# A change to a kernel

A Trainium2 kernel in Tile for eight cores. Each change is traced through the code before it is run; then its result is given, and at the end why.

## The inputs

From the reference program:

~~~python
D_MODEL = 1024
BATCH = 1
SEQ = 256
DEPTH = 1
HEAD_DIM = 64
NSA_HEADS = 8
NSA_KV_GROUPS = 2
NSA_HPG = NSA_HEADS // NSA_KV_GROUPS
NSA_WIDTH = NSA_HEADS * HEAD_DIM
NSA_KV_COLS = NSA_KV_GROUPS * HEAD_DIM
FOX_HEADS = 8
FOX_WIDTH = FOX_HEADS * HEAD_DIM
CMP_BLOCK = 32
CMP_STRIDE = 16
CMP_HIDDEN = 256
SEL_BLOCK = 64
SEL_TOPN = 16
SEL_Q_BLOCK = 32
WINDOW = 512
Q_BLOCK = 128
N_EXPERTS = 32
TOP_K = 4
D_FF = D_MODEL
SWIGLU_LIMIT = 7.0
SWIGLU_ALPHA = 1.702
RMS_EPS = 1e-6
NEG_INF = -1e30
FORCED_SCORE = 1e9
S1 = NSA_WIDTH
S2 = S1 + 6 * NSA_KV_COLS
S3 = S2 + 3 * NSA_HEADS
S4 = S3 + 3 * FOX_WIDTH
S5 = S4 + FOX_HEADS
D_IN = S5 + 2 * D_MODEL
kernel_name = 'hybrid_nsa_fox_moe_block'
~~~

The reference program's inputs, by name, type and shape, before any split over the cores:

~~~text
x: bfloat16 [1, 256, 1024]
g_attn: bfloat16 [1, 1024]
w_in: bfloat16 [1, 1024, 4896]
qn_nsa: bfloat16 [1, 64]
kn_cmp: bfloat16 [1, 64]
kn_sel: bfloat16 [1, 64]
kn_win: bfloat16 [1, 64]
pos_cmp_k: bfloat16 [1, 32, 64]
w_ck1: bfloat16 [1, 2048, 256]
b_ck1: bfloat16 [1, 256]
w_ck2: bfloat16 [1, 256, 64]
b_ck2: bfloat16 [1, 64]
pos_cmp_v: bfloat16 [1, 32, 64]
w_cv1: bfloat16 [1, 2048, 256]
b_cv1: bfloat16 [1, 256]
w_cv2: bfloat16 [1, 256, 64]
b_cv2: bfloat16 [1, 64]
b_nsa_gate: bfloat16 [1, 24]
qn_fox: bfloat16 [1, 64]
kn_fox: bfloat16 [1, 64]
b_forget: bfloat16 [1, 8]
w_up_nsa: bfloat16 [1, 512, 1024]
w_up_fox: bfloat16 [1, 512, 1024]
b_merge: bfloat16 [1, 2048]
w_out: bfloat16 [1, 1024, 1024]
g_mlp: bfloat16 [1, 1024]
w_router: bfloat16 [1, 1024, 32]
b_router: bfloat16 [1, 32]
w_e_gate: bfloat16 [1, 32, 1024, 1024]
b_e_gate: bfloat16 [1, 32, 1024]
w_e_up: bfloat16 [1, 32, 1024, 1024]
b_e_up: bfloat16 [1, 32, 1024]
w_e_down: bfloat16 [1, 32, 1024, 1024]
b_e_down: bfloat16 [1, 32, 1024]
~~~

## The kernel

This version passes the check below.

~~~python
import contextlib
import numpy as np
import ml_dtypes
from concourse import bass, mybir
BF = mybir.dt.bfloat16
F32 = mybir.dt.float32
F16 = mybir.dt.float16
ALU = mybir.AluOpType
ACT = mybir.ActivationFunctionType
AX = mybir.AxisListType
FOUR = ("core_b", "hbm")
ALL8 = ("core_a", "core_b", "hbm")
GROUPS = [list(range(8))]
D, T, H, DH = 1024, 256, 8, 64
NE, LE = 32, 4
CAP = 64
S1, S2, S3, S4, S5 = 512, 1280, 1304, 2840, 2848
NEG = -1e30
NW1 = 8
NW2 = 6
PACE = 4
NCMP = 15
W = [2, 4, 3, 4]
FILL = [6, 5, 2]
KW = [6, 16, 8, 6, 2, 0]
NTAB = 384 + 2 * NCMP
def input_shard_spec():
    e = (None, ALL8, None, None)
    return {
        "w_e_gate": e,
        "w_e_up": e,
        "w_e_down": e,
        "b_e_gate": (None, ALL8, None),
        "b_e_up": (None, ALL8, None),
        "b_e_down": (None, ALL8, None),
        "w_router": (None, ALL8, None),
        "w_ck1": (None, None, FOUR),
        "w_cv1": (None, None, FOUR),
        "b_ck1": (None, FOUR),
        "b_cv1": (None, FOUR),
        "w_ck2": (None, FOUR, None),
        "w_cv2": (None, FOUR, None),
        "w_up_nsa": (None, None, ALL8),
        "w_up_fox": (None, None, ALL8),
        "w_out": (None, None, ALL8),
    }
def _head_rows():
    rows = np.zeros((H, 128, H + 3), np.float32)
    for h in range(H):
        rows[h, :, h] = 1.0
        rows[h, :, H] = 2.0 ** (-(h + 1.0))
        rows[h, :, H + 1] = (h + 1) % 2
        rows[h, :, H + 2] = h % 2
    return rows.astype(ml_dtypes.bfloat16)
def kernel(tc, ins, outs):
    nc = tc.nc
    I = {k: v[0] for k, v in ins.items()}
    out = outs[0][0]
    x, w_in = I["x"], I["w_in"]
    tabs = nc.inline_tensor(_head_rows(), name="head_rows")
    pid_sp = nc.sync.partition_id()
    grp_sp = pid_sp // 4
    st = contextlib.ExitStack()
    with st:
        cst = st.enter_context(tc.sbuf_pool(name="cst", bufs=1))
        ps = st.enter_context(tc.psum_pool(name="ps", bufs=1))
        wpool = st.enter_context(tc.sbuf_pool(name="wexp", bufs=NW1))
        pa_stack = contextlib.ExitStack()
        pap = pa_stack.enter_context(tc.sbuf_pool(name="pa", bufs=1))
        KEEP = {"identb", "uub", "onesb", "sel12", "ball", "xeT", "sel", "selT", "ws", "iota", "rs2", "col", "hot", "xs", "mg", "oT", "yT", "at", "wup", "wo",
                "x1", "h2", "oall", "yall", "aall", "xcT", "gwc", "brf", "plog", "plall", "mhalf", "mone", "call", "cpart"}
        def P(shape, dtype, tag, bufs=4):
            return ps.tile(shape, dtype, name=tag, tag=tag, bufs=bufs)
        def S(shape, dtype, name, tag=None):
            return (cst if name in KEEP else pap).tile(shape, dtype, name=name, tag=tag or name)
        V, A, G, PE = nc.vector, nc.scalar, nc.gpsimd, nc.tensor
        rows = S([19, 128], BF, "rows")
        ball = S([128, D], BF, "ball")
        onesf = S([128, 128], F32, "onesf")
        identf = S([128, 128], F32, "identf")
        mhalf = S([128, 8], F32, "mhalf")
        V.memset(onesf[:], 1.0)
        mone = S([128, 2], F32, "mone")
        V.memset(mone[:], -1.0)
        V.memset(mhalf[:], -0.5)
        V.memset(rows[:], 0.0)
        G.affine_select(identf[:], onesf[:], [[1, 128]], ALU.is_equal, 0.0, base=0, channel_multiplier=-1)
        Q = nc.sync
        def wcols(dst, col, n):
            Q.dma_start(out=dst, in_=w_in[:, bass.ds(col, n)].rearrange("(k p) f -> p k f", p=128))
        def row8(nm):
            return I[nm].rearrange("(k p) -> k p", p=128)
        xs = S([128, 2, D], BF, "xs")
        rowg = S([1, D], BF, "rowg")
        wA = S([128, 8, 320], BF, "wA")
        gcols = S([128, 32], BF, "gcols")
        gall = S([128, 8, 32], BF, "gall")
        wC = S([128, 8, 32], BF, "wC")
        wM = S([128, 8, 256], BF, "wM")
        gb = S([128, 32], BF, "gb")
        hotb = S([128, 11], BF, "hotb")
        pos = S([16, 128], BF, "pos")
        w1 = S([128, 16, 64], BF, "w1")
        w2 = S([128, 64], BF, "w2")
        b2 = S([16, 2, 64], BF, "b2")
        wup = S([128, 8, 128], BF, "wup")
        wo = S([128, 8, 128], BF, "wo")
        wr = S([128, 32], BF, "wr")
        brt = S([128, 32], BF, "brt")
        def load(dst, src):
            Q.dma_start(out=dst, in_=src)
        G.dma_start(out=gb[:, 0:24], in_=I["b_nsa_gate"].unsqueeze(0).broadcast_to([128, 24]))
        G.dma_start(out=gb[:, 24:32], in_=I["b_forget"].unsqueeze(0).broadcast_to([128, 8]))
        small = []
        for i, (nm0, nm1) in enumerate([("qn_nsa", "qn_fox"), ("kn_sel", "kn_fox"), ("kn_win", None), ("kn_cmp", None)]):
            small.append((rows[i : i + 1, 0:64], I[nm0].unsqueeze(0)))
            if nm1:
                small.append((rows[i : i + 1, 64:128], I[nm1].unsqueeze(0)))
        small.append((rows[10:18, :], row8("g_mlp")))
        late = [
            (b2[:, 0, :], I["b_ck2"].unsqueeze(0).broadcast_to([16, 64])),
            (b2[:, 1, :], I["b_cv2"].unsqueeze(0).broadcast_to([16, 64])),
            (wr[:], I["w_router"]),
            (brt[:], I["b_router"].unsqueeze(0).broadcast_to([128, 32])),
        ]
        order_a = contextlib.ExitStack()
        order_b = contextlib.ExitStack()
        order_b.enter_context(tc.manual_schedule(engines={mybir.EngineType.PE}))
        order_a.enter_context(tc.manual_schedule(engines=set(mybir.ALL_ENGINES) - {mybir.EngineType.PE}))
        load(xs[:, 0, :], x[0:128, :])
        load(rowg[:], I["g_attn"].unsqueeze(0))
        first = S([1, 1], F32, "first")
        A.activation(first[:], onesf[0:1, 0:1], ACT.Square)
        A.dma_start(out=xs[:, 1, :], in_=x[128:256, :])
        A.dma_start(out=wo[:], in_=I["w_out"].rearrange("(p k) c -> p k c", k=8))
        A.dma_start(out=wup[64:128], in_=I["w_up_fox"].rearrange("(p k) c -> p k c", k=8))
        wcols(wC[:], pid_sp * 32 + S1, 32)
        load(gcols[:, 0:24], w_in[bass.ds(pid_sp * 128, 128), S2:S3])
        load(gcols[:, 24:32], w_in[bass.ds(pid_sp * 128, 128), S4:S5])
        for dst, src in [
            (0, pid_sp * 64),
            (64, pid_sp * 64 + S3),
            (128, pid_sp * 64 + (S3 + 512)),
            (192, (pid_sp % 4) * 128 + grp_sp * 64 + (S1 + 256)),
            (256, pid_sp * 64 + (S3 + 1024)),
        ]:
            wcols(wA[:, :, dst : dst + 64], src, 64)
            if dst == 64:
                load(hotb[:], tabs[bass.ds(pid_sp, 1)].rearrange("o p f -> (o p) f"))
        def compression(a):
            load(pos[:], I[f"pos_cmp_{a}"].rearrange("(j r) d -> j (r d)", r=2))
            load(w1[:], I[f"w_c{a}1"].rearrange("(j p) m -> p j m", p=128))
            load(rows[4:5, :].rearrange("o (r d) -> o r d", r=2), I[f"b_c{a}1"].unsqueeze(0).unsqueeze(0).broadcast_to([1, 2, 64]))
            for r in range(2):
                load(w2[64 * r : 64 * r + 64], I[f"w_c{a}2"])
        with tc.If(pid_sp < 4) as is_k:
            compression("k")
        with is_k.Else():
            compression("v")
        wcols(wM[:, :, 0:128], pid_sp * 128 + S5, 128)
        load(rows[8:10, :], I["b_merge"].rearrange("(j n p) -> n j p", j=2, p=128)[bass.ds(pid_sp, 1)].rearrange("o j p -> (o j) p"))
        load(rows[18:19, :], row8("g_mlp")[bass.ds(pid_sp, 1)])
        wcols(wM[:, :, 128:256], pid_sp * 128 + (S5 + D), 128)
        load(wup[0:64], I["w_up_nsa"].rearrange("(p k) c -> p k c", k=8))
        stages = [(0, "w_e_gate"), (0, "w_e_up"), (1, "w_e_gate"), (0, "w_e_down"), (1, "w_e_up"), (1, "w_e_down")]
        order = [(pr, nm, c) for pr, nm in stages for c in range(2)]
        recent = []
        wts = {}
        def prefetch(n, pool):
            for pr, nm, c in order[len(wts) // 2 : len(wts) // 2 + n]:
                for q in range(2):
                    wts[2 * pr + q, nm, c] = pool.tile([128, 8, 512], BF, name="wexp", tag="wexp")
                for h in range(2):
                    hs, ds = slice(h * 256, (h + 1) * 256), slice(c * 512 + h * 256, c * 512 + (h + 1) * 256)
                    for kh in range(2):
                        for q in range(2):
                            d = nc.sync.dma_start(
                                out=wts[2 * pr + q, nm, c][:, kh * 4 : kh * 4 + 4, hs],
                                in_=I[nm][2 * pr + q][kh * 512 : (kh + 1) * 512, ds].rearrange("(k p) f -> p k f", p=128),
                            )
                            pace = PACE if len(recent) < 88 else 2 * PACE
                            if len(recent) >= pace:
                                tc.add_manual_dep(
                                    d.ins,
                                    recent[-pace].ins.name,
                                    mybir.DependencyInfo(mybir.DependencyClass.Sync, mybir.DependencyReason.DATA),
                                    reason="pace the prefetch",
                                )
                            recent.append(d)
        prefetch(NW1 // 2, wpool)
        def bcast(dst, src, pattern, view=None):
            with tc.collective(replica_groups=GROUPS, shared_outs=[dst[:]], sems=1) as cc:
                (recv,) = cc.sems
                inc = cc.remote_dma_broadcast_einops(dst[:], src[:] if view is None else view, remote_sem=recv, **pattern)
                cc.wait_inc(recv, inc, acquire=[dst[:]])
        def rsqrt(dst, src, scale, eps):
            np_, n = dst.shape
            V.tensor_scalar(dst, src, scale, eps, ALU.mult, ALU.add)
            G.tensor_tensor(dst, dst, mhalf[0:np_, 0:n], ALU.pow)
        TT = [slice(0, 128), slice(128, 256)]
        Lo, Hi = slice(0, 64), slice(64, 128)
        uu = S([128, 384], F32, "uu")
        iota = S([128, 128], F32, "iota")
        ctab = S([128, 384], BF, "ctab")
        tab = S([128, NTAB], BF, "tab")
        tabf = S([128, NTAB], F32, "tabf")
        slope = S([128, 1], F32, "slope")
        sel12 = S([128, 12, CAP], BF, "sel12")
        score_blocks = [(0, 128, 1, 0), (128, 256, 1, -128), (384, NCMP, 16, 31), (384 + NCMP, NCMP, 16, 31 - 128)]
        def constants_0():
            G.memset(ctab[:], 0.0)
            for lo, n, step, base in score_blocks:
                G.iota(tabf[:, lo : lo + n], [[step, n]], base=base, channel_multiplier=-1, allow_small_or_imprecise_dtypes=True)
            G.affine_select(ctab[:, 0:128], ctab[:, 0:128], [[-1, 128]], ALU.is_ge, NEG, base=0, channel_multiplier=1)
            G.affine_select(ctab[:, 128:384], ctab[:, 128:384], [[-1, 256]], ALU.is_ge, NEG, base=128, channel_multiplier=1)
        def constants_1():
            G.memset(uu[:], 1.0)
            G.affine_select(uu[:], uu[:], [[1, 384]], ALU.is_ge, 0.0, base=-128, channel_multiplier=-1)
            G.iota(iota[:], [[1, 128]], base=0, channel_multiplier=0, allow_small_or_imprecise_dtypes=True)
        def constants_2():
            G.tensor_copy(slope[:], hotb[:, 8:9])
            G.tensor_scalar(tab[:], tabf[:], slope[:], None, ALU.mult)
            for lo, n, step, base in score_blocks:
                G.affine_select(tab[:, lo : lo + n], tab[:, lo : lo + n], [[-step, n]], ALU.is_ge, NEG, base=-base, channel_multiplier=1)
            for dst, src in late[0:2]:
                G.dma_start(out=dst, in_=src)
        def constants_3():
            G.memset(ball[:], 0.0)
            G.memset(sel12[:], 1.0)
            G.affine_select(sel12[:], sel12[:], [[1, 12], [0, CAP]], ALU.is_equal, 0.0, base=0, channel_multiplier=-1)
        pid_v = nc.vector.partition_id()
        identb = S([128, 128], BF, "identb")
        identh = S([128, 128], F16, "identh")
        onesb = S([128, 128], BF, "onesb")
        wide = S([128, 512], BF, "wide")
        V.memset(onesb[:], 1.0)
        V.memset(wide[:], 0.0)
        def warm(pt, n):
            for _ in range(n):
                PE.matmul(pt[:, 0:512], onesb[:], wide[:], start=True, stop=True)
        V.tensor_copy(identh[:], identf[:])
        V.tensor_copy(identb[:], identf[:])
        junk = S([128, D], BF, "junk")
        ss = S([128, 2], F32, "ss")
        rs = S([128, 2], F32, "rs")
        hn = S([128, 2, D], F16, "hn")
        hT = S([128, 8, T], F16, "hT")
        pgn = [P([128, 512], F32, "mm") for _ in range(2)]
        warm(pgn[0], W[0])
        for c in range(2):
            PE.matmul(pgn[c][:], onesb[0:1, :], rowg[:, c * 512 : (c + 1) * 512], start=True, stop=True)
        spare = P([128, 512], F32, "sm")
        warm(spare, W[1])
        for t in range(2):
            A.activation(junk[:], xs[:, t, :], ACT.Square, accum_out=ss[:, t : t + 1])
        constants_0()
        gates_in = contextlib.ExitStack()
        cc_g = gates_in.enter_context(tc.collective(replica_groups=GROUPS, shared_outs=[gall[:]], sems=1))
        for t in range(2):
            rsqrt(rs[:, t : t + 1], ss[:, t : t + 1], 1.0 / D, 1e-6)
            for c in range(2):
                V.scalar_tensor_tensor(hn[:, t, c * 512 : (c + 1) * 512], xs[:, t, c * 512 : (c + 1) * 512], rs[:, t : t + 1], pgn[c][:], ALU.mult, ALU.mult)
            if t == 0:
                constants_1()
            else:
                inc_g = cc_g.remote_dma_broadcast_einops(gall[:], gcols[:], remote_sem=cc_g.sems[0], repeat="R p f -> S p R f")
                cc_g.wait_inc(cc_g.sems[0], inc_g, acquire=[gall[:]])
                gates_in.close()
                for dst, src in small:
                    G.dma_start(out=dst, in_=src)
            ptx = P([128, 8, 128], F16, "mm")
            for k in range(8):
                PE.transpose(ptx[:, k, :], hn[:, t, k * 128 : (k + 1) * 128], identh[:])
            warm(spare, W[2 + t])
            if t == 0:
                A.copy(hT[:, :, TT[t]], ptx[:])
            else:
                A.copy(hT[:, 0:4, TT[t]], ptx[:, 0:4, :])
                V.tensor_copy(hT[:, 4:8, TT[t]], ptx[:, 4:8, :])
        ga = S([128, 2, 4, 8], F32, "ga")
        gbf = S([128, 32], F32, "gbf")
        hot = S([128, 8], F32, "hot")
        pg = P([128, 2, 32], F32, "sm")
        pk = P([128, 2, 128], F32, "mm")
        call = S([16, 8, 128], F32, "call")
        kvall = S([128, 8, 2, 64], F16, "kvall")
        cown = S([32, T], F16, "cown")
        call_c = S([32, 8, T], F16, "call_c")
        cg = S([32, 4, T], F16, "cg")
        shift = S([32, 96], F16, "shift")
        V.memset(shift[:], 0.0)
        V.tensor_copy(shift[:, 32:64], identf[0:32, 0:32])
        shares = contextlib.ExitStack()
        cc_s = shares.enter_context(tc.collective(replica_groups=GROUPS, shared_outs=[call_c[:], kvall[:], call[:]], sems=3))
        def own_columns():
            pown = P([32, T], F32, "mm")
            for k in range(8):
                PE.matmul(pown[:], wC[:, k, :], hT[:, k, :], start=(k == 0), stop=(k == 7))
            A.copy(cown[:], pown[:])
            inc = cc_s.remote_dma_broadcast_einops(call_c[:], cown[:], remote_sem=cc_s.sems[2], repeat="R p f -> S p R f")
            cc_s.wait_inc(cc_s.sems[2], inc, acquire=[call_c[:]])
        def kv_products():
            for j in range(2):
                for r in range(2):
                    for h in range(2):
                        PE.matmul(
                            pk[64 * r : 64 * r + 64, j, :],
                            shift[:, 32 - 32 * h : 96 - 32 * h],
                            cg[:, 2 * j + h].rearrange("p (i r) -> p r i", r=2)[:, r],
                            start=(h == 0),
                            stop=(h == 1),
                        )
        def gate_products(t):
            for k in range(8):
                PE.matmul(pg[:, t, :], hT[:, k, TT[t]], gall[:, k, :], start=(k == 0), stop=(k == 7))
        own_columns()
        constants_2()
        gate_products(0)
        gate_products(1)
        V.tensor_copy(gbf[:], gb[:])
        V.tensor_copy(hot[:], hotb[:, 0:8])
        gz = S([128, 2, 4], F32, "gz")
        for t in range(2):
            V.tensor_tensor(ga[:, t].rearrange("p j h -> p (j h)"), pg[:, t, :], gbf[:], ALU.add)
            V.tensor_tensor(ga[:, t], ga[:, t], hot[:].unsqueeze(1).broadcast_to([128, 4, 8]), ALU.mult)
        V.tensor_reduce(gz[:], ga[:], AX.X, ALU.add)
        lf = S([128, 2], F32, "lf")
        lfa = S([128, 2], F32, "lfa")
        fz = gz[:, :, 3]
        V.tensor_scalar(lfa[:], fz, -1.0, None, ALU.mult)
        V.tensor_tensor(lfa[:], lfa[:], fz, ALU.min)
        V.tensor_scalar(lf[:], fz, 0.0, None, ALU.min)
        gate = S([128, 2, 3], F32, "gate")
        posT = S([128, 16], F32, "posT")
        pq = P([128, 16], BF, "sm")
        PE.transpose(pq[:], pos[:], identb[0:16, 0:16])
        V.tensor_copy(posT[:], pq[:])
        blk = S([128, 2, 16, NCMP], F16, "blk")
        def blocks(r):
            pr = slice(64 * r, 64 * r + 64)
            src = pk[pr].rearrange("p j (c l) -> p j l c", c=16)
            for half in range(2):
                ls = slice(8 * half, 8 * half + 8)
                V.tensor_tensor(
                    blk[pr, :, ls, :],
                    src[:, :, :, half : half + NCMP],
                    posT[pr, ls].unsqueeze(1).unsqueeze(3).broadcast_to([64, 2, 8, NCMP]),
                    ALU.add,
                )
        qT = S([128, T], F32, "qT")
        kT = S([128, T], F32, "kT")
        kwT = S([64, T], F32, "kwT")
        own = S([128, 2, 64], F16, "own")
        kvg = S([128, 4, 2, 64], F16, "kvg")
        V.tensor_copy(cg[:], call_c[:, bass.ds(pid_v // 4 * 4, 4)])
        part_is = S([128, 2], F32, "part_is")
        V.tensor_copy(part_is[:], hotb[:, 9:11])
        vfox = S([128, 2, 64], F16, "vfox")
        qkn = S([128, 2, 3, 64], F32, "qkn")
        sq = S([128, 2, 4, 64], F32, "sq")
        ssh = S([128, 2, 4], F32, "ssh")
        prow = P([128, 20], BF, "sm")
        col = S([128, 19], F32, "col")
        pp = []
        def project(t):
            p_ = P([128, 512], F32, "mm")
            for k in range(8):
                PE.matmul(p_[:, 0:320], hT[:, k, TT[t]], wA[:, k, :], start=(k == 0), stop=(k == 7))
            pp.append(p_)
        def heads(t):
            return pp[t][:, 0:256].rearrange("p (h d) -> p h d", d=64)
        def squares(t):
            A.activation(sq[:, t], heads(t), ACT.Square)
        def scales(t):
            V.tensor_reduce(ssh[:, t], sq[:, t], AX.X, ALU.add)
            rsqrt(ssh[:, t], ssh[:, t], 1.0, 64e-6)
        def norms(t):
            V.tensor_scalar(ssh[:, t, 3:4], ssh[:, t, 3:4], part_is[:, 0:1], part_is[:, 1:2], ALU.mult, ALU.add)
            V.tensor_scalar(own[:, t, :], pp[t][:, 192:256], ssh[:, t, 3:4], None, ALU.mult)
            V.tensor_tensor(qkn[:, t], heads(t)[:, 0:3], ssh[:, t, 0:3].unsqueeze(2).broadcast_to([128, 3, 64]), ALU.mult)
        project(0)
        squares(0)
        A.activation(lfa[:], lfa[:], ACT.Exp)
        A.activation(lfa[:], lfa[:], ACT.Ln, bias=1.0)
        project(1)
        kv_products()
        squares(1)
        A.copy(vfox[:, 0, :], pp[0][:, 256:320])
        A.copy(vfox[:, 1, :], pp[1][:, 256:320])
        scales(0)
        blocks(0)
        blocks(1)
        V.tensor_tensor(lf[:], lf[:], lfa[:], ALU.subtract)
        scales(1)
        pm = P([128, 2, T], F32, "sm")
        def merge(j):
            for k in range(8):
                PE.matmul(pm[:, j, :], wM[:, k, j * 128 : (j + 1) * 128], hT[:, k, :], start=(k == 0), stop=(k == 7))
        merge(0)
        ph = P([128, NCMP], F32, "sm")
        for l in range(16):
            for j in range(2):
                PE.matmul(
                    ph[64 * j : 64 * j + 64],
                    w1[:, l, :],
                    blk[:, j, l],
                    start=(l == 0),
                    stop=(l == 15),
                )
        PE.transpose(prow[:, 0:19], rows[:], identb[0:19, 0:19])
        norms(0)
        V.tensor_copy(col[:], prow[:, 0:19])
        pc = P([1, T], F32, "sm")
        PE.matmul(pc[:], lf[:, 0:1], uu[:, 128:384], start=True, stop=False)
        PE.matmul(pc[:], lf[:, 1:2], uu[:, 0:256], start=False, stop=True)
        w2f = S([128, 128], F32, "w2f")
        G.memset(w2f[:], 0.0)
        b2f = S([16, 128], F32, "b2f")
        uub = S([128, 128], BF, "uub")
        G.tensor_copy(w2f[0:64, 0:64], w2[0:64])
        G.tensor_copy(w2f[64:128, 64:128], w2[64:128])
        z = S([128, NCMP], F32, "z")
        u = S([128, 16], F32, "u")
        V.memset(u[:], 0.0)
        uz = u[:, 0:NCMP]
        V.tensor_scalar(z[:], ph[:], col[:, 4:5], None, ALU.add)
        V.tensor_tensor(uz, z[:], z[:], ALU.mult)
        V.tensor_scalar(uz, uz, 0.044715, 1.0, ALU.mult, ALU.add)
        V.tensor_tensor(uz, uz, z[:], ALU.mult)
        norms(1)
        ncr = S([1, T], F32, "ncr")
        V.tensor_scalar(ncr[:], pc[:], -1.0, None, ALU.mult)
        inc_k = cc_s.remote_dma_broadcast_einops(kvall[:], own[:], remote_sem=cc_s.sems[0], repeat="R p t c -> S p R t c")
        G.tensor_copy(b2f[:], b2[:].rearrange("p j d -> p (j d)"))
        A.activation(uz, uz, ACT.Tanh, scale=0.7978845608028654)
        A.activation(gate[:], gz[:, :, 0:3], ACT.Tanh, scale=0.5)
        V.tensor_scalar(uz, uz, 0.5, 0.5, ALU.mult, ALU.add)
        V.tensor_tensor(uz, uz, z[:], ALU.mult)
        segs = [(slice(0, 128), 0, 1), (slice(128, 384), 1, 2)]
        pkc = P([16, 128], F32, "sm")
        pqk = P([128, 2, T], F32, "mm")
        pkv = P([64, 2, T], F16, "sm")
        sc3 = {}
        sc3[1] = P([128, 512], F32, "mm")
        def bias(br):
            if br != 1:
                sc3[br] = P([128, 512], F32, "mm")
            PE.matmul(sc3[br][:, 0:384], identb[:], (ctab if br == 3 else tab)[:, 0:384], start=True, stop=False)
        def qk_transposes(t):
            for j in range(2):
                PE.transpose(pqk[:, j, TT[t]], qkn[:, t, j : j + 2].rearrange("p h d -> p (h d)"), identf[:])
        qk_transposes(0)
        bias(1)
        bias(3)
        merge(1)
        qk_transposes(1)
        PE.matmul(pkc[:], u[:], w2f[:], start=True, stop=True)
        bias(2)
        kg = S([128, 2], F32, "kg")
        V.tensor_scalar(kg[:], col[:, 1:3], 8.0, None, ALU.mult)
        V.tensor_scalar(qT[:], pqk[:, 0, :], col[:, 0:1], None, ALU.mult)
        A.activation(kT[Hi], pqk[Hi, 1, :], ACT.Copy, scale=kg[Hi, 0:1])
        cpart = S([16, 128], F32, "cpart")
        V.tensor_copy(cpart[:], pkc[:])
        bmf = S([128, 2], F32, "bmf")
        V.tensor_scalar(bmf[:], col[:, 8:10], 0.5, None, ALU.mult)
        kcg = S([64, 1], F32, "kcg")
        V.tensor_scalar(kcg[:], col[0:64, 3:4], 8.0, None, ALU.mult)
        V.tensor_scalar(gate[:], gate[:], 0.5, 0.5, ALU.mult, ALU.add)
        V.tensor_copy(uub[:], uu[:, 127:255])
        G.affine_select(gate[:, 0, 0:1], gate[:, 0, 0:1], [[0, 1]], ALU.is_ge, 0.0, base=-31, channel_multiplier=1)
        inc_c = cc_s.remote_dma_broadcast_einops(call[:], cpart[:], remote_sem=cc_s.sems[1], repeat="R p f -> S p R f")
        cc_s.wait_inc(cc_s.sems[0], inc_k, acquire=[kvall[:]])
        cc_s.wait_inc(cc_s.sems[1], inc_c, acquire=[call[:]])
        shares.close()
        nmx = S([128, 2, 4], F32, "nmx")
        rsum = S([128, 2, 4], F32, "rsum")
        mg = S([128, 2, T], F32, "mg")
        for seg, qt, nk in segs:
            PE.matmul(sc3[3][:, seg], onesf[0:1, :], ncr[:, 0 : 128 * nk], start=False, stop=False)
        qk_of = {1: (qT[Lo], kT[Lo]), 2: (qT[Lo], kwT[Lo]), 3: (qT[Hi], kT[Hi])}
        def scores(*branches):
            for seg, qt, nk in segs:
                for br in branches:
                    qa, ka = qk_of[br]
                    PE.matmul(sc3[br][:, seg], qa[:, qt * 128 : (qt + 1) * 128], ka[:, 0 : 128 * nk], start=False, stop=(qt == 1))
        pb = {br: S([128, 384], F16, f"p{br}") for br in (1, 2, 3)}
        pT = {br: S([128, 3, 128], F16, f"pT{br}") for br in (1, 2, 3)}
        po = P([128, 2, 4, 64], F32, "sm")
        def maxima(br):
            for seg, qt, nk in segs:
                V.tensor_reduce(nmx[:, qt, br : br + 1], sc3[br][:, seg], AX.X, ALU.max, negate=True)
        def exps(br):
            for seg, qt, nk in segs:
                A.activation(pb[br][:, seg], sc3[br][:, seg], ACT.Exp, bias=nmx[:, qt, br : br + 1], accum_out=rsum[:, qt, br : br + 1])
        scores(3)
        V.tensor_copy(kvg[:], kvall[:, bass.ds((pid_v // 4) * 4, 4)])
        for j in range(2):
            for t in range(2):
                PE.transpose(pkv[:, j, TT[t]], kvg[:, 2 * j, t, :], identh[:])
        maxima(3)
        exps(3)
        V.tensor_scalar(kT[Lo], pkv[:, 0, :], kg[Lo, 0:1], None, ALU.mult)
        A.activation(kwT[:], pkv[:, 1, :], ACT.Copy, scale=kg[Lo, 1:2])
        scores(1)
        scores(2)
        kvc = S([16, 128], F32, "kvc")
        vc = S([NCMP, 64], F16, "vc")
        kcn = S([NCMP, 64], F32, "kcn")
        kss = S([NCMP, 1], F32, "kss")
        V.tensor_reduce(
            kvc[:].rearrange("p (a d) -> p a d", a=2),
            call[:, :, bass.ds((pid_v // 4) * 64, 64)].rearrange("p (a r) d -> p a d r", a=2),
            AX.X,
            ALU.add,
        )
        V.tensor_tensor(kvc[:], kvc[:], b2f[:], ALU.add)
        A.activation(kcn[:], kvc[0:NCMP, 0:64], ACT.Square, accum_out=kss[:])
        rsqrt(kss[:], kss[:], 1.0, 64e-6)
        for dst, src in late[2:4]:
            G.dma_start(out=dst, in_=src)
        constants_3()
        for j, nm in enumerate(["b_e_gate", "b_e_up", "b_e_down"]):
            Q.dma_start(out=ball[4 * j : 4 * j + 4, :], in_=I[nm])
        A.copy(vc[:], kvc[0:NCMP, 64:128])
        def p_transposes(br):
            pt = P([128, 3, 128], F16, "mm")
            for j in range(3):
                PE.transpose(pt[:, j, :], pb[br][:, j * 128 : (j + 1) * 128], identh[:])
            V.tensor_copy(pT[br][:], pt[:])
        v_of = {1: kvg[:, 1], 2: kvg[:, 3], 3: vfox[:]}
        def values(br):
            PE.matmul(po[:, 0, br, :], pT[br][:, 0, :], v_of[br][:, 0], start=True, stop=True)
            for kt in range(2):
                PE.matmul(po[:, 1, br, :], pT[br][:, 1 + kt, :], v_of[br][:, kt], start=(kt == 0), stop=(kt == 1))
        pkt = P([64, NCMP], F32, "sm")
        kcT = S([64, NCMP], F32, "kcT")
        sc = P([128, 2, NCMP], F32, "sm")
        pcm = S([128, 2, NCMP], F16, "pcm")
        pct = P([NCMP, 2, 128], F16, "sm")
        pcT = S([NCMP, 2, 128], F16, "pcT")
        poc = P([128, 2, 64], F32, "mm")
        coef = S([128, 2, 4], F32, "coef")
        osc = S([128, 2, 64], F32, "osc")
        on = S([128, 2, 2, 64], F16, "on")
        maxima(1)
        exps(1)
        p_transposes(3)
        values(3)
        maxima(2)
        exps(2)
        V.tensor_scalar(kcn[:], kvc[0:NCMP, 0:64], kss[:], None, ALU.mult)
        PE.transpose(pkt[:], kcn[:], identf[0:NCMP, 0:NCMP])
        V.tensor_scalar(kcT[:], pkt[:], kcg[:], None, ALU.mult)
        p_transposes(1)
        for qt in range(2):
            PE.matmul(sc[:, qt, :], identb[:], tab[:, 384 + NCMP * qt : 384 + NCMP * (qt + 1)], start=True, stop=False)
            PE.matmul(sc[:, qt, :], qT[Lo, TT[qt]], kcT[:], start=False, stop=True)
        values(1)
        V.tensor_reduce(nmx[:, :, 0], sc[:], AX.X, ALU.max, negate=True)
        for qt in range(2):
            A.activation(pcm[:, qt, :], sc[:, qt, :], ACT.Exp, bias=nmx[:, qt, 0:1], accum_out=rsum[:, qt, 0:1])
        p_transposes(2)
        values(2)
        V.reciprocal(coef[:, :, 1:4], rsum[:, :, 1:4])
        V.tensor_tensor(coef[:, :, 1:3], coef[:, :, 1:3], gate[:, :, 1:3], ALU.mult)
        for qt in range(2):
            PE.transpose(pct[:, qt, :], pcm[:, qt, :], identh[:])
        V.tensor_copy(pcT[:], pct[:])
        for qt in range(2):
            PE.matmul(poc[:, qt, :], pcT[:, qt, :], vc[:], start=True, stop=True)
        for t in range(2):
            A.activation(osc[:, t, :], po[:, t, 1, :], ACT.Copy, scale=coef[:, t, 1:2])
        for t in range(2):
            A.activation(on[:, t, 1, :], po[:, t, 3, :], ACT.Copy, scale=coef[:, t, 3:4])
        V.reciprocal(coef[:, :, 0], rsum[:, :, 0])
        V.tensor_tensor(coef[:, :, 0], coef[:, :, 0], gate[:, :, 0], ALU.mult)
        for t in range(2):
            V.scalar_tensor_tensor(osc[:, t, :], po[:, t, 2, :], coef[:, t, 2:3], osc[:, t, :], ALU.mult, ALU.add)
        for t in range(2):
            V.scalar_tensor_tensor(on[:, t, 0, :], poc[:, t, :], coef[:, t, 0:1], osc[:, t, :], ALU.mult, ALU.add)
        pot = P([128, T], F16, "sm")
        for t in range(2):
            PE.transpose(pot[:, TT[t]], on[:, t].rearrange("p b d -> p (b d)"), identh[:])
        oT = S([128, T], F16, "oT")
        V.tensor_copy(oT[:], pot[:])
        for j in range(2):
            A.activation(mg[:, j, :], pm[:, j, :], ACT.Tanh, bias=bmf[:, j : j + 1], scale=0.5)
        xcT = S([128, T], F32, "xcT")
        pxc = P([128, T], BF, "sm")
        xcol = S([128, 2, 128], BF, "xcol")
        V.tensor_copy(xcol[:], xs[:, :, bass.ds(pid_v * 128, 128)])
        for t in range(2):
            PE.transpose(pxc[:, TT[t]], xcol[:, t, :], identb[:])
        V.tensor_copy(xcT[:], pxc[:])
        gwc = S([128, 33], F32, "gwc")
        V.tensor_scalar(gwc[:, 0:32], wr[:], col[:, 18:19], None, ALU.mult)
        V.memset(gwc[:, 32:33], 1.0)
        brf = S([128, 32], F32, "brf")
        V.tensor_copy(brf[:], brt[:])
        order_a.close()
        def keep_warm(n, src):
            idle = P([128, 512], F32, "mm")
            for _ in range(n):
                PE.matmul(idle[:], onesb[:], src, start=True, stop=True)
        keep_warm(KW[0], xs[:, 0, 0:512])
        oall = S([128, 8, T], F16, "oall", "rx0")
        with tc.collective(replica_groups=GROUPS, shared_outs=[oall[:]], sems=1) as cc:
            (recv,) = cc.sems
            inc = 0
            for half in (Lo, Hi):
                view = oT[half].rearrange_multi_partition("(a k) f -> a k f", k=8)
                inc += cc.remote_dma_broadcast_einops(oall[half], view, remote_sem=recv, repeat="R a k f -> S (R a) k f")
            cc.wait_inc(recv, inc, acquire=[oall[:]])
        pa_stack.close()
        w2pool = st.enter_context(tc.sbuf_pool(name="wexp2", bufs=NW2, reuse_waits="tile"))
        prefetch(NW2 // 2, w2pool)
        ex = st.enter_context(tc.sbuf_pool(name="ex", bufs=2, reuse_waits="tile"))
        lt = st.enter_context(tc.sbuf_pool(name="late", bufs=1, reuse_waits="tile"))
        def L(shape, dtype, name, tag=None):
            return lt.tile(shape, dtype, name=name, tag=tag or name)
        pya = P([128, T], F32, "mm")
        pyb = P([128, T], F32, "mm")
        for r in range(8):
            PE.matmul(pya[:], wup[Lo, r, :], oall[Lo, r, :], start=(r == 0), stop=(r == 7))
            PE.matmul(pyb[:], wup[Hi, r, :], oall[Hi, r, :], start=(r == 0), stop=(r == 7))
        keep_warm(KW[1], xs[:, 0, 0:512])
        ya = L([128, T], F32, "ya")
        yb = L([128, T], F32, "yb")
        yT = S([128, T], F16, "yT")
        V.scalar_tensor_tensor(ya[:], mg[:, 0, :], 1.0, pya[:], ALU.add, ALU.mult)
        V.scalar_tensor_tensor(yb[:], mg[:, 1, :], 1.0, pyb[:], ALU.add, ALU.mult)
        V.tensor_tensor(yT[:], ya[:], yb[:], ALU.add)
        yall = S([128, 8, T], F16, "yall", "rx1")
        bcast(yall, yT, dict(repeat="R a k f -> S (R a) k f"), yT[:].rearrange_multi_partition("(a k) f -> a k f", k=8))
        paT = P([128, T], F32, "mm")
        for r in range(8):
            PE.matmul(paT[:], wo[:, r, :], yall[:, r, :], start=(r == 0), stop=(r == 7))
        pat = P([128, 2, 128], F32, "mm")
        for t in range(2):
            for r in range(8):
                PE.matmul(pat[:, t, :], yall[:, r, t * 128 : (t + 1) * 128], wo[:, r, :], start=(r == 0), stop=(r == 7))
        aT = L([128, T], F16, "aT")
        V.tensor_copy(aT[:], paT[:])
        x1cT = L([128, T], F32, "x1cT")
        V.scalar_tensor_tensor(x1cT[:], aT[:], 0.5, xcT[:], ALU.mult, ALU.add)
        sqT = L([128, T], F32, "sqT")
        A.activation(sqT[:], x1cT[:], ACT.Square)
        at = S([128, 2, 128], F16, "at")
        A.copy(at[:], pat[:])
        pl = P([128, 2, 33], F32, "sm")
        for t in range(2):
            tt = slice(t * 128, (t + 1) * 128)
            PE.matmul(pl[:, t, 0:32], x1cT[:, tt], gwc[:, 0:32], start=True, stop=True)
            PE.matmul(pl[:, t, 32:33], sqT[:, tt], gwc[:, 32:33], start=True, stop=True)
        keep_warm(KW[2], xs[:, 0, 0:512])
        plog = S([128, 2, 33], F32, "plog")
        V.tensor_copy(plog[:], pl[:])
        aall = S([128, 2, D], F16, "aall", "rx0")
        plall = S([128, 8, 2, 33], F32, "plall")
        with tc.collective(replica_groups=GROUPS, shared_outs=[aall[:], plall[:]], sems=2) as cc:
            ra, rb = cc.sems
            inc_a = cc.remote_dma_broadcast_einops(aall[:], at[:], remote_sem=ra, repeat="R p t c -> S p t (R c)")
            inc_b = cc.remote_dma_broadcast_einops(plall[:], plog[:], remote_sem=rb, repeat="R p t c -> S p R t c")
            cc.wait_inc(ra, inc_a, acquire=[aall[:]])
            cc.wait_inc(rb, inc_b, acquire=[plall[:]])
        x1b = S([128, 2, D], BF, "h2")
        rs2 = S([128, 2], F32, "rs2")
        lgs = L([128, 2, 33], F32, "lgs")
        lg = L([128, 2, 32], F32, "lg")
        top8 = L([128, 2, 8], F32, "top8")
        nv1 = L([128, 2], F32, "nv1")
        msk = L([128, 2, 4], BF, "msk")
        cw = L([128, 2, 4], F32, "cw")
        e4 = L([128, 2, 4], F32, "e4")
        se = L([128, 2], F32, "se")
        order_c = contextlib.ExitStack()
        order_c.enter_context(tc.manual_schedule(engines={mybir.EngineType.DVE, mybir.EngineType.Activation, mybir.EngineType.Pool}))
        for t in range(2):
            V.scalar_tensor_tensor(x1b[:, t, :], aall[:, t, :], 0.5, xs[:, t, :], ALU.mult, ALU.add)
        for t in range(2):
            keep_warm(KW[3 + t], x1b[:, t, 0:512])
        V.tensor_reduce(lgs[:], plall[:].rearrange("p r t e -> p t e r"), AX.X, ALU.add)
        rsqrt(rs2[:], lgs[:, :, 32], 1.0 / D, 1e-6)
        for t in range(2):
            V.scalar_tensor_tensor(lg[:, t, :], lgs[:, t, 0:32], rs2[:, t : t + 1], brf[:], ALU.mult, ALU.add)
            V.max(top8[:, t, :], lg[:, t, :])
        lgl = lg[:, :, bass.ds(pid_v * LE, LE)]
        V.tensor_tensor(msk[:], lgl, top8[:, :, 3:4].broadcast_to([128, 2, 4]), ALU.is_ge)
        V.tensor_copy(cw[:], lgl)
        pp = P([128, 2, 4], F32, "sm")
        PE.matmul(pp[:, 0, :], uub[:], msk[:, 0, :], start=True, stop=True)
        PE.matmul(pp[:, 1, :], onesb[:], msk[:, 0, :], start=True, stop=False)
        PE.matmul(pp[:, 1, :], uub[:], msk[:, 1, :], start=False, stop=True)
        pn = P([1, 4], F32, "mm")
        for t in range(2):
            PE.matmul(pn[:], onesb[:, 0:1], msk[:, t, :], start=(t == 0), stop=(t == 1))
        PIECES = [(0, 0, 512), (1, 0, 256), (1, 256, 512)]
        accb = [P([128, 512], F32, "sm") for _ in range(4)]
        accs = [[b[:] for b in accb[0:2]]] + [[b[:, t * 256 : t * 256 + 256] for t in range(2)] for b in accb[2:4]]
        for acc in accb:
            PE.matmul(acc[:], ball[32:33, 0:128], ball[32:33, 0:512], start=True, stop=False)
        keep_warm(KW[5], x1b[:, 1, 0:512])
        V.tensor_scalar(nv1[:], top8[:, :, 0], -1.0, None, ALU.mult)
        posm = L([128, 2, 4], F32, "posm")
        V.tensor_scalar(posm[:], msk[:], -4096.0, 4096.0, ALU.mult, ALU.add)
        V.tensor_tensor(posm[:], posm[:], pp[:], ALU.add)
        selr = L([128, 2, 4, CAP], F16, "selr")
        sel = S([128, 2, 4, CAP], BF, "sel")
        for t in range(2):
            V.tensor_tensor(
                sel[:, t],
                iota[:, 0:CAP].unsqueeze(1).broadcast_to([128, 4, CAP]),
                posm[:, t].unsqueeze(2).broadcast_to([128, 4, CAP]),
                ALU.is_equal,
            )
            A.activation(selr[:, t], sel[:, t], ACT.Copy, scale=rs2[:, t : t + 1])
        cnt = L([1, 1], mybir.dt.int32, "cnt")
        V.tensor_reduce(cnt[:], pn[:], AX.X, ALU.max)
        for t in range(2):
            A.activation(cw[:, t, :], cw[:, t, :], ACT.Exp, bias=nv1[:, t : t + 1])
            A.activation(e4[:, t, :], top8[:, t, 0:4], ACT.Exp, bias=nv1[:, t : t + 1], accum_out=se[:, t : t + 1])
        G.tensor_tensor(cw[:], cw[:], msk[:], ALU.mult)
        G.tensor_tensor(se[:], se[:], mone[:], ALU.pow)
        G.tensor_tensor(cw[:], cw[:], se[:].unsqueeze(2).broadcast_to([128, 2, 4]), ALU.mult)
        cwb = L([128, 2, 4, 2], BF, "cwb")
        cwf = L([128, 2, 4], F32, "cwf")
        G.tensor_copy(cwb[:, :, :, 0], cw[:])
        G.tensor_tensor(cwf[:], cw[:], cwb[:, :, :, 0], ALU.subtract)
        G.tensor_copy(cwb[:, :, :, 1], cwf[:])
        order_c.close()
        def gated(pg):
            gc = ex.tile([128, 512], F32, name="gc", bufs=4)
            th = ex.tile([128, 512], F16, name="th", bufs=4)
            V.tensor_scalar(gc[:], pg[:], 7.0, None, ALU.min)
            A.activation(th[:], gc[:], ACT.Tanh, scale=0.851)
            return gc, th
        def merged(gate, pu):
            gc, th = gate
            uc = ex.tile([128, 512], F32, name="uc")
            hd = ex.tile([128, 512], BF, name="hd")
            V.tensor_scalar(uc[:], pu[:], 7.0, -7.0, ALU.min, ALU.max)
            V.scalar_tensor_tensor(uc[:], uc[:], 1.0, gc[:], ALU.add, ALU.mult)
            V.scalar_tensor_tensor(hd[:], th[:], 1.0, uc[:], ALU.add, ALU.mult)
            return hd
        def combine_part(i, lhs, ye, last):
            c, lo, hi = PIECES[i]
            for t in range(2):
                PE.matmul(accs[i][t], lhs[:, t, :], ye[:, lo:hi], start=False, stop=last and (i == 0 or t == 1))
        def more_slots(e, pos, cw):
            sb = L([128, 2, 128], BF, "sb", "x1cT")
            selr2 = L([128, 2, 128], F16, "selr2")
            for t in range(2):
                V.tensor_scalar(selr2[:, t, :], iota[:], pos[:, t, 0:1], rs2[:, t : t + 1], ALU.is_equal, ALU.mult)
                V.tensor_scalar(sb[:, t], iota[:], pos[:, t, 0:1], None, ALU.is_equal)
            bias = L([3, D], BF, "bias")
            for j, nm in enumerate(["gate", "up", "down"]):
                G.dma_start(out=bias[j : j + 1, :], in_=I["b_e_" + nm][bass.ds(e, 1)])
            xo = L([128, 8, 128], BF, "xo")
            for kk in range(2):
                pt = P([128, 4, 128], F32, "mm")
                for q in range(4):
                    k = 4 * kk + q
                    for t in range(2):
                        PE.matmul(pt[:, q], x1b[:, t, k * 128 : (k + 1) * 128], selr2[:, t, :], start=(t == 0), stop=(t == 1))
                    A.activation(xo[:, k], pt[:, q], ACT.Copy, scale=col[:, 10 + k : 11 + k])
            pw = P([128, 2], F32, "mm")
            pt = P([128, 2, 128], BF, "mm")
            for t in range(2):
                PE.matmul(pw[:], sb[:, t], cw[:, t, 0, :], start=(t == 0), stop=(t == 1))
                PE.transpose(pt[:, t, :], sb[:, t], identb[:])
            wso = L([128, 1], F32, "wso")
            sTo = L([128, 2, 128], BF, "sTo", "sqT")
            V.tensor_reduce(wso[:], pw[:], AX.X, ALU.add)
            V.tensor_copy(sTo[:], pt[:])
            def rows_of(j, c, lhs):
                pt = P([128, 512], F32, "mm")
                PE.matmul(pt[:], identb[0:3, j : j + 1].broadcast_to([3, 128]), bias[:, c * 512 : (c + 1) * 512], start=True, stop=False)
                for h in range(2):
                    wt = L([128, 4, 512], BF, "wt")
                    src = I["w_e_" + "gate up down".split()[j]][bass.ds(e, 1), h * 512 : (h + 1) * 512, c * 512 : (c + 1) * 512]
                    G.dma_start(out=wt[:], in_=src.rearrange("o (k p) f -> p (o k) f", p=128))
                    for k in range(4):
                        PE.matmul(pt[:], lhs[:, 4 * h + k, :], wt[:, k, :], start=False, stop=(h == 1 and k == 3))
                return pt
            ho = ex.tile([128, 8, 128], BF, name="hdT")
            for c in range(2):
                hd = merged(gated(rows_of(0, c, xo)), rows_of(1, c, xo))
                pt = P([128, 4, 128], BF, "mm")
                for j in range(4):
                    PE.transpose(pt[:, j, :], hd[:, j * 128 : (j + 1) * 128], identb[:])
                A.activation(ho[:, 4 * c : 4 * c + 4, :], pt[:], ACT.Copy, scale=0.5)
            for c in range(2):
                py = rows_of(2, c, ho)
                ye = ex.tile([128, 512], BF, name="ye")
                A.activation(ye[:], py[:], ACT.Copy, scale=wso[:])
                for i in [(0,), (1, 2)][c]:
                    combine_part(i, sTo, ye, False)
            tp, tw = L([128, 2, 4], F32, "tp"), L([128, 2, 4, 2], BF, "tw")
            V.tensor_copy(tp[:], pos[:])
            V.tensor_copy(pos[:, :, 0:3], tp[:, :, 1:4])
            V.tensor_scalar(pos[:, :, 3:4], tp[:, :, 0:1], -128.0, None, ALU.add)
            V.tensor_copy(tw[:], cw[:])
            V.tensor_copy(cw[:, :, 0:3], tw[:, :, 1:4])
            V.tensor_copy(cw[:, :, 3:4], tw[:, :, 0:1])
        n_max = nc.values_load(cnt[0:1, 0:1], min_val=0, max_val=T)
        with tc.If(n_max > CAP):
            V.tensor_scalar(posm[:], posm[:], -float(CAP), None, ALU.add)
            with tc.For_i(0, (n_max + (127 - CAP)) // 128 * LE, 1) as i:
                more_slots(i % LE, posm, cwb)
        xeT = S([128, 8, 4, CAP], BF, "xeT")
        for kk in range(4):
            pt = P([128, 2, 4, CAP], F32, "mm")
            for q in range(2):
                k = 2 * kk + q
                for t in range(2):
                    PE.matmul(pt[:, q], x1b[:, t, k * 128 : (k + 1) * 128], selr[:, t], start=(t == 0), stop=(t == 1))
            for q in range(2):
                k = 2 * kk + q
                if q == 0:
                    V.tensor_scalar(xeT[:, k], pt[:, q], col[:, 10 + k : 11 + k], None, ALU.mult)
                else:
                    A.activation(xeT[:, k], pt[:, q], ACT.Copy, scale=col[:, 10 + k : 11 + k])
        x1o = []
        for i, (c, lo, hi) in enumerate(PIECES):
            n = (hi - lo) // 8
            own = bass.ds(pid_v * n + (c * 512 + lo), n)
            x1o.append(L([128, 2, n], F32, f"x1o{i}"))
            V.scalar_tensor_tensor(x1o[i][:], aall[:, :, own], 0.5, xs[:, :, own], ALU.mult, ALU.add)
        def product(pt, pr, nm, row, lhs, c, lo, hi, ks=range(8)):
            for q in range(2 if ks[0] == 0 else 0):
                PE.matmul(pt[64 * q : 64 * q + 64, lo:hi], sel12[:, row + 2 * pr + q, :], ball[:, c * 512 + lo : c * 512 + hi], start=True, stop=False)
            for k in ks:
                for q in range(2):
                    PE.matmul(pt[64 * q : 64 * q + 64, lo:hi], lhs(k, q), wts[2 * pr + q, nm, c][:, k, lo:hi], start=False, stop=(k == 7))
        gcs, hds, hdTs = {}, {}, {}
        def gate_half(pr, c):
            pg = P([128, 512], F32, "mm")
            product(pg, pr, "w_e_gate", 0, lambda k, q: xeT[:, k, 2 * pr + q, :], c, 0, 512)
            gcs[pr, c] = gated(pg)
        def up_half(pr, c):
            pu = P([128, 512], F32, "mm")
            product(pu, pr, "w_e_up", 4, lambda k, q: xeT[:, k, 2 * pr + q, :], c, 0, 512)
            hds[pr, c] = merged(gcs[pr, c], pu)
        def hidden_transposes(pr, c):
            if c == 0:
                hdTs[pr] = ex.tile([128, 8, 128], BF, name="hdT")
            pt = P([128, 4, 128], BF, "mm")
            for j in range(4):
                PE.transpose(pt[:, j, :], hds[pr, c][:, j * 128 : (j + 1) * 128], identb[:])
            A.activation(hdTs[pr][:, 4 * c : 4 * c + 4, :], pt[:], ACT.Copy, scale=0.5)
        yes, pys = {}, {}
        def down_part(pr, c, lo, hi, ks=range(8)):
            if ks[0] == 0 and (lo == 0 or len(ks) < 8):
                pys[pr, c] = P([128, 512], F32, "mm")
                yes[pr, c] = ex.tile([128, 512], BF, name="ye")
            py, ye = pys[pr, c], yes[pr, c]
            product(py, pr, "w_e_down", 8, lambda k, q: hdTs[pr][:, k, 64 * q : 64 * q + 64], c, lo, hi, ks)
            if ks[-1] == 7:
                A.activation(ye[:, lo:hi], py[:, lo:hi], ACT.Copy, scale=ws[:, pr : pr + 1])
        def down_half(pr, c):
            down_part(pr, c, 0, 512)
        def combine_half(pr, c):
            for i in [(0,), (1, 2)][c]:
                combine_part(i, selT[:, pr], yes[pr, c], False)
        def halves(f, pr):
            for c in range(2):
                f(pr, c)
        halves(gate_half, 0)
        ws = S([128, 2], F32, "ws")
        selT = S([128, 2, 2, 128], BF, "selT")
        ptb = P([128, 2, 2, 128], BF, "mm")
        pws = P([128, 2, 2, 2], F32, "mm")
        for pr in range(2):
            pw = pws[:, pr]
            for t in range(2):
                pair = sel[:, t, 2 * pr : 2 * pr + 2, :].rearrange("p e s -> p (e s)")
                PE.matmul(pw.rearrange("p e h -> p (e h)"), pair, cwb[:, t, 2 * pr : 2 * pr + 2, :].rearrange("p e h -> p (e h)"), start=(t == 0), stop=(t == 1))
                PE.transpose(ptb[:, pr, t, :], pair, identb[:])
            for q in range(2):
                hs = slice(64 * q, 64 * q + 64)
                V.tensor_reduce(ws[hs, pr : pr + 1], pw[hs, q, :], AX.X, ALU.add)
        A.copy(selT[:], ptb[:])
        prefetch(len(order), wpool)
        halves(up_half, 0)
        halves(gate_half, 1)
        halves(hidden_transposes, 0)
        halves(down_half, 0)
        up_half(1, 0)
        halves(combine_half, 0)
        up_half(1, 1)
        widths = [hi - lo for c, lo, hi in PIECES]
        part = [L([128, 2, n], BF, f"part{i}") for i, n in enumerate(widths)]
        got = [L([128, 8, 2, n // 8], BF, f"got{i}") for i, n in enumerate(widths)]
        fin = [L([128, 2, n // 8], BF, f"fin{i}") for i, n in enumerate(widths)]
        res = [L([128, 2, n], BF, f"res{i}") for i, n in enumerate(widths)]
        spare = P([128, 512], F32, "mm")
        def warm_up(n):
            for _ in range(n):
                PE.matmul(spare[:], onesb[:], sel12[:, 0:8].rearrange("p r s -> p (r s)"), start=True, stop=True)
        with tc.collective(replica_groups=GROUPS, shared_outs=[g[:] for g in got + res], sems=6) as cc:
            sm, inc, last = cc.sems, {}, []
            def scatter(i):
                combine_part(i, selT[:, 1], yes[1, PIECES[i][0]], True)
                if i == 0:
                    V.tensor_copy(part[i][:, 0, :], accs[i][0])
                    A.copy(part[i][:, 1, :], accs[i][1])
                else:
                    A.copy(part[i][:], accb[1 + i][:].rearrange("p (t c) -> p t c", t=2))
                inc[i] = cc.remote_dma_broadcast_einops(got[i][:], part[i][:], remote_sem=sm[i], rearrange="R p t (S c) -> S p R t c")
            def gather(i):
                cc.wait_inc(sm[i], inc[i], acquire=[got[i][:]])
                pf = P([128, 2, widths[i] // 8], F32, "mm")
                for r in range(8):
                    mm = PE.matmul(pf[:], identb[:], got[i][:, r], start=(r == 0), stop=(r == 7))
                V.tensor_tensor(fin[i][:], pf[:], x1o[i][:], ALU.add)
                last.append(mm)
            def spread(i):
                inc[3 + i] = cc.remote_dma_broadcast_einops(res[i][:], fin[i][:], remote_sem=sm[3 + i], repeat="R p t c -> S p t (R c)")
            hidden_transposes(1, 0)
            warm_up(FILL[0])
            hidden_transposes(1, 1)
            down_part(1, 0, 0, 256)
            warm_up(FILL[1])
            down_part(1, 0, 256, 512)
            warm_up(FILL[2])
            scatter(0)
            down_part(1, 1, 0, 256)
            ye_1 = yes[1, 1]
            scatter(1)
            down_part(1, 1, 256, 512, range(0, 4))
            yes[1, 1], ye_2 = ye_1, yes[1, 1]
            yes[1, 1] = ye_2
            down_part(1, 1, 256, 512, range(4, 8))
            gather(0)
            spread(0)
            scatter(2)
            gather(1)
            spread(1)
            gather(2)
            spread(2)
            order_b.close()
            for i, (c, lo, hi) in enumerate(PIECES):
                cc.wait_inc(sm[3 + i], inc[3 + i], acquire=[res[i][:]])
                d = nc.sync.dma_start(out=out[:, c * 512 + lo : c * 512 + hi].rearrange("(t p) f -> p t f", p=128), in_=res[i][:])
                if i < 2:
                    tc.add_manual_dep(
                        d.ins,
                        last[2].ins.name,
                        mybir.DependencyInfo(mybir.DependencyClass.Sync, mybir.DependencyReason.DATA),
                        reason="exchanges of the last piece first",
                    )
~~~

## The check

Each version is built for the chip and then run in the instruction-level simulator with its race detector on. The run must end, and the outputs must be finite and agree with the reference within bounds. A version can fail by a data race, a semaphore race, a deadlock, NaN or inf, wrong values, a read of memory that it has not written, or a refusal by the build. The simulator fills memory that was never written with NaN and refuses most reads of bytes that still belong to an earlier tile. Tile gives a tile its slot at its first write; tiles of one tag take their slots in the order in which the code first writes them, while other ready work may be reordered; a deadlock over slots is found when the kernel is built. The race detector takes semaphore waits and drains, with what follows from them, as order. Queue order serves between TensorE's matmuls and transposes, except in the row-tile case below; on another engine it does not order a compute instruction's write after an earlier compute instruction's read, whatever the distance. It also counts as data races, when nothing orders them, two engines on one PSUM bank and 32-partition quadrant, reads included; two matmuls from different row tiles of one tiling mode into one bank and quadrant; and two Pool instructions in which different Q7 cores both read or both write the same 16 partitions, the cores being counted from each operand's start partition. A wait on an engine's compute instruction covers its earlier compute instructions. Most reads of SBUF or PSUM bytes last written under another tensor's name are refused, padding included.

## Change 1, to the kernel above

~~~diff
--- before.py
+++ after.py
@@ -20,8 +20,8 @@
 NW2 = 6
 PACE = 4
 NCMP = 15
-W = [2, 4, 3, 4]
-FILL = [6, 5, 2]
+W = [2, 2, 1, 3]
+FILL = [6, 0, 0]
 KW = [6, 16, 8, 6, 2, 0]
 NTAB = 384 + 2 * NCMP
 def input_shard_spec():
@@ -256,10 +256,15 @@
         constants_0()
         gates_in = contextlib.ExitStack()
         cc_g = gates_in.enter_context(tc.collective(replica_groups=GROUPS, shared_outs=[gall[:]], sems=1))
-        for t in range(2):
-            rsqrt(rs[:, t : t + 1], ss[:, t : t + 1], 1.0 / D, 1e-6)
-            for c in range(2):
-                V.scalar_tensor_tensor(hn[:, t, c * 512 : (c + 1) * 512], xs[:, t, c * 512 : (c + 1) * 512], rs[:, t : t + 1], pgn[c][:], ALU.mult, ALU.mult)
+        def normed(t, c):
+            cs = slice(c * 512, (c + 1) * 512)
+            V.scalar_tensor_tensor(hn[:, t, cs], xs[:, t, cs], rs[:, t : t + 1], pgn[c][:], ALU.mult, ALU.mult)
+        rsqrt(rs[:, 0:1], ss[:, 0:1], 1.0 / D, 1e-6)
+        for t in range(2):
+            normed(t, 0)
+            if t == 0:
+                rsqrt(rs[:, 1:2], ss[:, 1:2], 1.0 / D, 1e-6)
+            normed(t, 1)
             if t == 0:
                 constants_1()
             else:
@@ -352,7 +357,6 @@
         kwT = S([64, T], F32, "kwT")
         own = S([128, 2, 64], F16, "own")
         kvg = S([128, 4, 2, 64], F16, "kvg")
-        V.tensor_copy(cg[:], call_c[:, bass.ds(pid_v // 4 * 4, 4)])
         part_is = S([128, 2], F32, "part_is")
         V.tensor_copy(part_is[:], hotb[:, 9:11])
         vfox = S([128, 2, 64], F16, "vfox")
@@ -388,10 +392,11 @@
         A.copy(vfox[:, 0, :], pp[0][:, 256:320])
         A.copy(vfox[:, 1, :], pp[1][:, 256:320])
         scales(0)
+        V.tensor_copy(cg[:], call_c[:, bass.ds(pid_v // 4 * 4, 4)])
         blocks(0)
-        blocks(1)
         V.tensor_tensor(lf[:], lf[:], lfa[:], ALU.subtract)
         scales(1)
+        blocks(1)
         pm = P([128, 2, T], F32, "sm")
         def merge(j):
             for k in range(8):
~~~

### Trace

1. The hunks, in order.
   - Constants: `W` becomes `[2, 2, 1, 3]` and `FILL` becomes `[6, 0, 0]`. They count the filler matmuls into `pgn[0]`, the early `spare` (tag "sm") and the late `spare` (tag "mm").
   - Norm loop: a helper `normed(t, c)` writes `hn[:, t, cs]` from `xs`, `rs` and `pgn[c]`. The `rsqrt` for column 0 of `rs` moves ahead of the loop, and the one for column 1 moves between `normed(0, 0)` and `normed(0, 1)`.
   - The line `V.tensor_copy(cg[:], call_c[...])` is removed from its place after the `kvg` tile call. It touches `cg` [32, 4, 256] F16 and `call_c`.
   - The same line is added after `scales(0)` and before `blocks(0)`. `blocks(1)` moves from behind `blocks(0)` to behind `scales(1)`. `blocks` touches `pk` (tag "mm"), `posT` and `blk`.

2. Filler counts. `warm(pgn[0], 2)` runs before the `rowg` matmuls, which overwrite both `pgn` tiles with `start=True`. The early `spare` gets 2, then 1, then 3 matmuls, so it is still first written at the same place. Its results are read by nobody. `warm_up(FILL[0])` runs 6 times and is the first write of the late `spare`; `warm_up(0)` emits nothing. No tag's order of first writes changes. No semaphore is counted in these fillers by hand. This closes.

3. Norm loop by hand. New order on VectorE: `tensor_scalar` on `rs[:, 0:1]`, `normed(0, 0)`, `tensor_scalar` on `rs[:, 1:2]`, `normed(0, 1)`, `normed(1, 0)`, `normed(1, 1)`. On Pool: `constants_0`, pow on column 0, pow on column 1, `constants_1`, then for t = 1 the broadcast of `gcols` and the `small` loads. Does any reader come before its pow? `normed(0, *)` reads column 0, traced after pow 0. `normed(1, *)` reads column 1, traced after pow 1. `ss[:, 1:2]` is written by the ScalarE `Square` loop before either. Each consumer is traced after its producer, so Tile emits the waits.

4. Can the manual order stall there? Pool's pow 1 waits on VectorE's second `tensor_scalar`, which is behind `normed(0, 0)`, which waits on pow 0. Pow 0 sits ahead of pow 1 on Pool, so the chain runs forward only. `constants_1` writes `uu` and `iota`, and neither is needed by the norms. The transposes of t = 0 come after both `normed(0, *)`, so `hn[:, 0]` is complete. The operands of `normed` are the old ones: one PSUM tensor, one SBUF tensor and a pointer scalar. This closes.

5. `blocks(1)` behind `scales(1)`. `blocks(1)` reads `pk[64:128]` and writes `blk[64:128]`. Who reads `blk`? The `ph` matmuls take `blk[:, j, l]`, traced after `merge(0)`, hence after `blocks(1)` in either version. `scales(1)` needs `squares(1)` on ScalarE, whose `project(1)` result precedes everything here. Does VectorE wait on a later PE instruction? No: `scales(1)` only reduces `sq[:, 1]` and starts a Pool pow, and `blocks(1)` reads `pk`, whose matmuls precede `merge(0)`. The slot of `pk` is released a little later, and its next user in tag "mm" is a score tile traced further down. The reorder of `blocks` alone closes.

6. The copy into `cg`. Question: which instructions read `cg`, and are they traced before or after the new place? The only reader is `kv_products`:
   `cg[:, 2 * j + h].rearrange("p (i r) -> p r i", r=2)[:, r]`
   as the moving operand of 8 matmuls (j, r, h each 0 to 1). The definition sits above `own_columns()`, but what counts is where the call stands. The code after the change reads, in order:
   `project(0)`, `squares(0)`, Exp, Ln, `project(1)`, `kv_products()`, `squares(1)`, the two `vfox` copies, `scales(0)`, then `V.tensor_copy(cg[:], ...)`, `blocks(0)`.
   The call `kv_products()` is not in any hunk. It stands above the added copy, and the removed copy was the one that stood above it.

7. Is there another writer of `cg`? Its tile call `cg = S([32, 4, T], F16, "cg")` allocates only. No memset of it exists; the memset just below writes `shift`. The collective's `shared_outs` lists `call_c`, `kvall` and `call`, and not `cg`. So the copy is the sole writer, and at the time of the first matmul no write to `cg` has been traced.

8. The first trip by hand: j = 0, r = 0, h = 0. The matmul writes `pk[0:64, 0, :]` from `shift[:, 32:96]` and the even columns of `cg[:, 0]`. The middle trip, j = 1, r = 0, h = 0, reads `cg[:, 2]`. The last, j = 1, r = 1, h = 1, reads the odd columns of `cg[:, 3]`. All four slices of `cg` are read, all 32 partitions, none written before.

9. Could the waits still put the copy first? Tile takes dependencies from the order of the code. With the read traced first and the write second, the edge between them is a write after a read: the VectorE copy waits for the PE matmuls. That is the opposite of what the data needs. PE is under `manual_schedule` too, so `kv_products` keeps its place directly behind `project(1)`, and VectorE keeps the copy behind `scales(0)`. Nothing in the printed code adds an edge from the copy to the matmuls.

10. What do the matmuls then see? `cg` has its own tag in the pool "pa" with one buffer, and no earlier tile of that tag. A tile gets its slot at its first write, and the first write comes after these reads. So the reads concern bytes that nobody has written under that name; memory never written holds NaN. If the read were let through, `shift` has zeros, and zero times NaN is still NaN, so `pk`, `blk`, `ph` and the compressed keys would be spoiled. The read itself comes earlier than any such value.

11. Could it appear as a deadlock instead? If the scheduler insisted on a slot for `cg` before the matmul, and the slot came only with the copy, which waits on the matmul, the build would see a cycle. The lines shown do not state how a reader without a prior write is treated in scheduling, so this stays a lesser possibility. As a data race it is unlikely, because the two accesses are ordered, only the wrong way round.

12. The remaining place: the moved copy reads `call_c`, which is acquired by `cc_s.wait_inc(cc_s.sems[2], inc, acquire=[call_c[:]])` in `own_columns`, well ahead of either place. Its source is sound. Its result now reaches nobody, since no reader of `cg` follows.

13. Weighing. The filler counts, the norm interleave and the move of `blocks(1)` close. The copy into `cg` now stands below its only reader, on every schedule and every core. The forecast is a failure by a read of memory not yet written, met at the first `kv_products` matmul; a refusal or deadlock at the build over the missing first write ranks behind it.

Verdict before the run: it reads memory that it has not written, or goes out of bounds (chance of passing: 2 in 100).

### Result

The version read memory that it had not written, or went out of bounds.

~~~text
concourse.bass_interp.WorkerFailure: Worker process crashed during simulation: 1 (exit code 1), 2 (exit code 1), 3 (exit code 1), 4 (exit code 1), 5 (exit code 1), 6 (exit code 1), 7 (exit code 1), 8 (exit code 1)
Worker 1 raised RuntimeError: Attempt to read data for sbuf tensor cg_315 (id: 61) accessed memory that's uninitialized
(The other workers' errors are in this exception's `raised`, and on stderr.)
~~~

## Trying a fix

Steps 6 to 9 found it. The `sbuf tensor cg_315` of the message is the tile `cg`, read by `kv_products()` ahead of its only writer, the copy placed after `scales(0)`. A repair must trace that call after the copy; moving the call keeps the later copy.

~~~diff
--- before.py
+++ after.py
@@ -388,5 +388,4 @@
         A.activation(lfa[:], lfa[:], ACT.Ln, bias=1.0)
         project(1)
-        kv_products()
         squares(1)
         A.copy(vfox[:, 0, :], pp[0][:, 256:320])
@@ -394,4 +393,5 @@
         scales(0)
         V.tensor_copy(cg[:], call_c[:, bass.ds(pid_v // 4 * 4, 4)])
+        kv_products()
         blocks(0)
         V.tensor_tensor(lf[:], lf[:], lfa[:], ALU.subtract)
~~~

The matmuls now follow the write of `cg` and still precede `blocks(0)`. TensorE keeps its order `project(1)`, `kv_products`, `merge(0)`, so `pk` keeps its turn in tag "mm". `scales(0)` needs only `project(0)`, ScalarE and Pool, so no wait points back at `kv_products`. `blocks(1)` and `norms` still release `pk` and `pp` before the score tiles need them. A fault hidden behind the first one is the remaining, small risk. Chance of passing: 94 in 100.

The patched version passed the check.

The run confirms that writing `cg` before the `kv_products()` matmuls removes the fault, though the patched version was not run on a chip. The patch cures it, and the only wait it brings between TensorE and VectorE for `cg` is the one the data needs. On TensorE `kv_products()`, and `merge(0)` queued behind it, now come after a copy that follows `scales(0)` on VectorE. No run tested the filler counts or the norm order alone.

## Why change 1 failed

The rule that decides the case is the check's: memory must be written before it is read. Tile takes its waits from program order, so outside a loop a write that stands below the read cannot supply the data. In the passing kernel the copy into `cg` stood ahead of `project(0)`, and so of `kv_products()`, which protected the read.

On hardware the failing version would also be wrong (this was not run): the matmuls would put whatever bytes lie in the slot through `pk` and `blk` into the compressed keys and values, and the later copy would reach no reader.

The trace in hindsight. Step 6 decided it, seeing that the call `kv_products()` "is not in any hunk" and stands below the removed copy and above the added one; step 7 closed it by finding no other writer.

Step 5 is inexact in "`scales(1)` only reduces `sq[:, 1]` and starts a Pool pow": through `rsqrt` it also issues a VectorE `tensor_scalar` on `ssh[:, 1]` between the two. Its conclusion stands.

Step 11's doubt is settled: the build gave a program and the failure came in simulation. Step 9's account of the direction of the edge is consistent with the result, though the message does not show the edge. The filler counts, the norm order and the move of `blocks(1)` remain in the patched version.

To carry over. When a copy that fills a buffer is moved down, find every call that reads the buffer, including calls of helpers defined far above and absent from the diff, and check that each still stands below the copy.
